# A change to a kernel

A Trainium2 kernel in raw Bass. Each change is traced through the code before it is run; then its result is given, and at the end why.

## The inputs

From the reference program:

~~~python
D_MODEL = 1024
BATCH = 1
SEQ = 512
DEPTH = 2
HEAD_DIM = 64
N_HEADS = D_MODEL // HEAD_DIM
BRANCH_WIDTH = N_HEADS * HEAD_DIM
N_MIXERS = 2
DILATED_PAIRS = ((128, 1), (512, 4), (2048, 16))
N_DIL_GROUPS = len(DILATED_PAIRS)
T5_BUCKETS = 32
T5_MAX_DISTANCE = 1024
GRID_W = 64
NA_ROWS = 8
NA_COLS = 16
NA_COL_BLOCK = 16
NA_SLAB = NA_COL_BLOCK + NA_COLS
RMS_EPS = 1e-6
NEG_INF = -1e30
N_A_LAYERS = (DEPTH + N_MIXERS - 1) // N_MIXERS
N_B_LAYERS = DEPTH // N_MIXERS
A_IN_COLS = N_DIL_GROUPS * 3 * BRANCH_WIDTH + BRANCH_WIDTH
B_IN_COLS = 4 * BRANCH_WIDTH
DEPTH_2 = 1
RWKV_HEADS = 8
RWKV_HEAD_DIM = 64
RWKV_WIDTH = RWKV_HEADS * RWKV_HEAD_DIM
DECAY_LORA = 64
ICLR_LORA = 64
GN_EPS = 64e-5
ATT_HEADS = 8
ATT_HEAD_DIM = 64
ATT_WIDTH = ATT_HEADS * ATT_HEAD_DIM
KV_LATENT = 128
IDX_HEADS = 8
IDX_HEAD_DIM = 64
TOPK_MAX = 256
Q_BLOCK = 128
NUM_BUCKETS = 32
MAX_DISTANCE = 128
NORM_EPS = 1e-6
N_SHIFT = 3 * RWKV_WIDTH + DECAY_LORA + ICLR_LORA
def setup_inputs(seed=0):
    out = dict(first_inputs(seed))
    for name, value in second_inputs(seed + 1).items():
        if name != "x":
            out[name + "_2"] = value
    return out
def setup_inputs(seed=0):
    import zlib
    import numpy as np
    out = dict(_drawn_inputs(seed))
    spreads = {}
    factors = {'norm_gain': 8.0,
     'a_q_gain': 8.0,
     'a_k_gain': 8.0,
     't5_bias': 8.0,
     'b_q_gain': 8.0,
     'b_k_gain': 8.0,
     'b_rpb': 7.016,
     'ada_b_2': 5.012,
     'norm_g_2': 4.584,
     'w2_2': 7.31,
     'a0_2': 2.811,
     'k_k_2': 49.984,
     'k_a_2': 4.95,
     'lnx_g_2': 64.0,
     'lnx_b_2': 200.0,
     'kv_norm_g_2': 24.944,
     'w_uk_2': 3.067,
     'rel_bias_2': 42.914,
     'w0_2': 3.783}
    for name, (base, spread) in spreads.items():
        noise = np.random.default_rng([zlib.crc32(name.encode()), seed]).standard_normal(out[name].shape)
        drawn = base * np.exp(spread * noise) if base else spread * noise
        out[name] = __import__('jax').numpy.asarray(drawn.astype(out[name].dtype))
    for name, factor in factors.items():
        out[name] = (out[name] * factor).astype(out[name].dtype)
    return out
~~~

## The kernel

This version passes the check below. Parts that the changes do not touch are left out, as marked.

~~~python
from contextlib import ExitStack
import numpy as np
import concourse.bass as bass
from concourse import mybir
F32 = mybir.dt.float32
F32R = mybir.dt.float32r
ALU = mybir.AluOpType
ACT = mybir.ActivationFunctionType
P = 128
SEQ = 512
D = 1024
KT = D // P
# ... lines 13 to 18 left out
BH = 3
# ... lines 20 to 32 left out
CH = 64
LINE = 16
NCH = SEQ // CH
# ... lines 36 to 72 left out
        half, exact = T5_BUCKETS // 2, T5_BUCKETS // 4
# ... lines 74 to 108 left out
    T.held = []
    nc.all_engine_barrier()
def col(tile, k):
    return tile[:, k:k + 1]
def stage_in(nc, T, I):
    with ExitStack() as ctx:
        sb = lambda n, s: ctx.enter_context(nc.sbuf_tensor(n, s, F32))
        sem = lambda n: T.sem(n)
        ps_t = ctx.enter_context(nc.psum_tensor("si_turn", [P, 2, 512], F32))
        ps_rows = ctx.enter_context(nc.psum_tensor("si_rows", [P, 5, 512], F32))
        ps_ss = ctx.enter_context(nc.psum_tensor("si_ss", [P, 512], F32))
# ... lines 120 to 127 left out
        s_turn, s_kept = sem("si_turned"), sem("si_kept")
# ... lines 129 to 131 left out
        s_ng, s_acc = sem("si_norm_gains"), sem("si_squares_added")
        s_sq, s_ss, s_ln, s_eps = sem("si_sq"), sem("si_ss"), sem("si_ln"), sem("si_eps")
        sq = sb("si_sq_x", [P, 2, SEQ])
# ... lines 135 to 226 left out
def add_square(nc, dve, T, sq, squared, added, k):
    dve.wait_ge(squared, k + 1)
    if k >= 2:
        dve.wait_ge(added, k - 1)
    nc.vector.tensor_tensor(T.rn[:, :], T.rn[:, :], sq[:, k % 2, :], ALU.add).then_inc(added, 1)
# ... lines 232 to 235 left out
def attention_layer(nc, T, I, L):
# ... lines 237 to 252 left out
    X, Y, HH, HL = L.x, L.y, T.HH, T.HL
# ... lines 254 to 290 left out
    with ExitStack() as ctx:
        sb = lambda n, s: ctx.enter_context(nc.sbuf_tensor(f"{name}_{n}", s, F32))
        pb = lambda n, s: ctx.enter_context(nc.psum_tensor(f"{name}_{n}", s, F32))
        rb = lambda n, s: ctx.enter_context(nc.sbuf_tensor(f"{name}_{n}", s, F32R))
        sem = lambda n: T.sem(f"{name}_{n}")
# ... lines 296 to 300 left out
        sq = sb("sq", [P, 2, SEQ])
        sqh, sql = rb("sq_high", [P, SEQ]), rb("sq_low", [P, SEQ])
        gtmp = sq[:, 0, :]
        rn = sb("rn", [P, SEQ])
        bias = sb("bias", [P, BH, L.bias_cols])
# ... lines 306 to 331 left out
        ps_ss = pb("ss", [P, 512])
        s_small = sem("gains_in")
# ... lines 334 to 340 left out
        s_g, s_acc = sem("gains_ready"), sem("squares_added")
        s_proj, s_pf = sem("projected"), sem("proj_free")
        s_sq, s_ss, s_ln, s_r = sem("squared"), sem("sum_sq"), sem("ln"), sem("r")
# ... lines 344 to 350 left out
        s_y = sem("y_kept")
# ... lines 352 to 373 left out
        def _(pe):
# ... lines 375 to 428 left out
            def turn(t, h):
                A, r = 2 * t + h, t % ROWS
                pe.wait_ge(s_pn, A + 1)
                n = len(L.chunks[r])
                if t:
                    pe.wait_ge(s_y, t)
                if L.bank_per_head:
                    if t:
                        pe.wait_ge(s_pbk if h else s_pa, t)
                elif A:
                    pe.wait_ge(s_pa, A)
                    pe.wait_ge(s_pbk, A)
                for c in range(n):
                    bank, c0 = L.turn_at(h, c)
                    mm = nc.tensor.transpose(ps_pt[:, bank, c0:c0 + P], probs[:, h, c * P:(c + 1) * P], T.ident)
                    if c == L.act_chunks(h, n) - 1:
                        mm.then_inc(s_Ta, 1)
                    elif c == n - 1:
                        mm.then_inc(s_Tb, 1)
# ... lines 448 to 539 left out
        def _(act):
# ... lines 541 to 544 left out
            def split_high(b):
# ... lines 546 to 548 left out
                nc.scalar.activation(wh[:, slot_of(b), :, :], raw[:, n % RAW, :, :], ACT.Copy).then_inc(s_wh, 1)
            split_high(order[0])
            for k in range(KT):
                act.wait_ge(s_ht, k + 1)
                nc.scalar.activation(HH[:, k, :], logits[:, k % 2, 0:SEQ], ACT.Copy).then_inc(s_hh, 1)
# ... lines 554 to 559 left out
            def inv_norm(p, u):
                n = NQK * p + u
                act.wait_ge(s_ss, n + 1)
                if n:
                    act.wait_ge(s_pf, UNITS * p + u if u else UNITS * (p - 1) + NQK)
                nc.scalar.activation(rn[:, :], ps_ss[:, :], ACT.Ln, scale=1.0 / HD, bias=T.eps[:, 0:1]).then_inc(s_ln, 1)
                act.wait_ge(s_ln, n + 1)
                nc.scalar.activation(rn[:, :], rn[:, :], ACT.Exp, scale=-0.5).then_inc(s_r, 1)
            def after_projection(p, u):
                act.wait_ge(s_proj, UNITS * p + u + 1)
                if u < NQK:
# ... lines 571 to 575 left out
                    nc.scalar.activation(sq[:, u % 2, :], ps_proj[:, (UNITS * p + u) % 2, :], ACT.Square).then_inc(s_sq, 1)
                    act.wait_ge(s_sq, n + 1)
                    if n:
                        act.wait_ge(s_ss, n)
                    nc.scalar.activation(sqh[:, :], sq[:, u % 2, :], ACT.Copy).then_inc(s_sqh, 1)
                if u == GATE:
# ... lines 582 to 584 left out
                    nc.scalar.activation(gtmp, ps_proj[:, (UNITS * p + u) % 2, :], ACT.Exp, scale=-1.0).then_inc(s_ge, 1)
                for b in feed[p, u]:
                    split_high(b)
            def exps(t, h):
# ... lines 589 to 596 left out
                nc.scalar.activation(into[:, h, 0:n], logits[:, h, 0:n], ACT.Exp, scale=-1.0,
                                     bias=col(peak, 2 * h + 1), accum_out=col(total, h)).then_inc(s_exp, 1)
                if r == ROWS - 1 and 2 * p + h + BH < HEADS:
                    load_bias(2 * p + h + BH)
            def y_high(k):
                act.wait_ge(s_y, 4 * (k + 1))
                if k == 0:
                    act.wait_ge(s_proj, UNITS * PAIRS)
                nc.scalar.activation(HH[:, k, :], Y[:, k, :], ACT.Copy).then_inc(s_yh, 1)
            def act_normal(t, h):
# ... lines 607 to 611 left out
                nc.scalar.activation(probs[:, h, 0:n], raw_probs[:, h, 0:n], ACT.Copy, scale=col(inv, h)).then_inc(s_pn, 1)
            def keep_pt(t, h):
# ... lines 614 to 621 left out
                nc.scalar.activation(pt[:, h, 0:n, :], ps_pt[:, bank, c0:c0 + n * P].rearrange("p (c n) -> p c n", n=P),
                                     ACT.Copy).then_inc(s_pa, 1)
            def load_ada(n):
                act.dma_start(ada_w[:, n % ADA_SLOTS, :], ada[:, n // 3, n % 3, :]).then_inc(s_ada[n % ADA_SLOTS], 16)
            if L.masked:
                act.wait_ge(s_cin, 32)
                nc.scalar.activation(cact[:, :], cvec[:, :], ACT.Exp, scale=-1.0).then_inc(s_ce, 1)
# ... lines 629 to 677 left out
            for m in range(KT):
# ... lines 679 to 683 left out
                if m >= 3:
                    act.wait_ge(s_acc, m - 2)
                nc.scalar.activation(sq[:, m % 2, :] if m else T.rn[:, :], L.x_out[:, m, :], ACT.Square).then_inc(s_nsq, 1)
            act.wait_ge(s_nss, 1)
            nc.scalar.activation(T.rn[:, :], ps_ss[:, :], ACT.Ln, scale=1.0 / D, bias=T.eps[:, 0:1]).then_inc(s_nln, 1)
            act.wait_ge(s_nln, 1)
            nc.scalar.activation(T.rn[:, :], T.rn[:, :], ACT.Exp, scale=-0.5).then_inc(s_nr, 1)
        @block.gpsimd
        def _(pool):
# ... lines 693 to 707 left out
            def after_unit(p, u):
                if u < NQK:
                    n = NQK * p + u
                    pool.wait_ge(s_sqh, n + 1)
                    nc.gpsimd.tensor_tensor(sql[:, :], sq[:, u % 2, :], sqh[:, :], ALU.subtract).then_inc(s_sql, 1)
# ... lines 713 to 733 left out
        def _(dve):
# ... lines 735 to 737 left out
            for k in range(KT):
                if k >= 2:
                    dve.wait_ge(s_h, k - 1)
                nc.vector.scalar_tensor_tensor(out=logits[:, k % 2, 0:SEQ], in0=X[:, k, :], scalar=col(ngain, k),
                                               in1=T.rn[:, :], op0=ALU.mult, op1=ALU.mult).then_inc(s_ht, 1)
# ... lines 743 to 745 left out
            dve.wait_ge(s_small, 16 * 2 * NQK)
            for n in range(0, NQK, 2):
                nc.vector.tensor_scalar(col(gains, n), col(gains, n), HD ** -0.5, None, ALU.mult).then_inc(s_g, 1)
            dve.wait_ge(s_g, G)
            def take(p, u):
# ... lines 751 to 753 left out
                if u < NQK:
                    dve.wait_ge(s_r, NQK * p + u + 1)
# ... lines 756 to 777 left out
            def soft_peak(t, h):
# ... lines 779 to 788 left out
                first, last = col(peak, 2 * h), col(peak, 2 * h + 1)
                for n, (banks, c0, w, l0, b0) in enumerate(segs):
# ... lines 791 to 793 left out
                    nc.vector.tensor_tensor_reduce(
                        logits[:, h, l0:l0 + w], ps_s[:, banks[h], c0[h]:c0[h] + w], bias[:, head % BH, b0:b0 + w], -1.0,
                        HUGE if n == 0 else first, ALU.add, ALU.min,
                        last if final else first).then_inc(s_l2 if final else s_l1, 1)
            def invert(t, h):
# ... lines 799 to 802 left out
                nc.vector.reciprocal(col(inv, h), col(total, h)).then_inc(s_rc, 1)
            def normal(t, h):
# ... lines 805 to 808 left out
                nc.vector.tensor_scalar(probs[:, h, 0:n], probs[:, h, 0:n], col(inv, h), None, ALU.mult).then_inc(s_pn, 1)
# ... lines 810 to 821 left out
            def keep_y(t):
# ... lines 823 to 825 left out
                nc.vector.tensor_tensor(Y[:, p, r * P:(r + 1) * P][:, ::-1], ps_pt[:, bank, c0:c0 + P],
                                        gate[:, p % 2, r * P:(r + 1) * P][:, ::-1], ALU.mult).then_inc(s_y, 1)
# ... lines 828 to 855 left out
            def add_ada(n):
                dve.wait_ge(s_ada[n % ADA_SLOTS], 16 * (n // ADA_SLOTS + 1))
                rows, into = ada_w[:, n % ADA_SLOTS, :], ada_sum[:, n % 3, :]
                if n < 3:
                    dve.wait_ge(s_c, 3)
                    nc.vector.tensor_scalar(into, rows, col(cact, 0), None, ALU.mult).then_inc(s_as, 1)
# ... lines 862 to 989 left out
S_PLAN = [(kind, TILE0[kind] + j, C_COLS[kind] + j * P) for kind in ("q", "wdad", "pr", "pk", "pv")
          for j in range(1 if kind == "wdad" else 4)]
def modulated_projections(nc, T, I):
    X, HH, HL = T.X0, T.HH, T.HL
    with ExitStack() as ctx:
        sb = lambda n, s: ctx.enter_context(nc.sbuf_tensor(f"m_{n}", s, F32))
        pb = lambda n, s: ctx.enter_context(nc.psum_tensor(f"m_{n}", s, F32))
        sem = lambda n: T.sem(f"m_{n}")
# ... lines 998 to 1006 left out
        sq = sb("sq", [P, 1, SEQ])
        rn = sb("rn", [P, SEQ])
        latg = sb("latg", [P, 1])
        ps_mod, ps_wi = pb("mod", [P, 512]), pb("wi", [P, 512])
        ps = pb("proj", [P, 2, 512])
        ps_ss = pb("ss", [P, 512])
# ... lines 1013 to 1016 left out
        s_proj, s_take = sem("projected"), sem("taken")
# ... lines 1018 to 1021 left out
        plan = []
        for kind in ("ckv", "ki", "qi"):
# ... lines 1024 to 1055 left out
        def _(pe):
            for u in range(NU):
# ... lines 1058 to 1070 left out
                if u >= 2:
                    pe.wait_ge(s_take, u - 1)
# ... lines 1073 to 1078 left out
                if plan[u][0] == "ckv":
                    pe.wait_ge(s_lsq, 1)
                    nc.tensor.matmul(ps_ss[:, :], T.ones, sq[:, 0, :], start=True, stop=True).then_inc(s_lss, 1)
        @block.scalar
        def _(act):
            nc.scalar.preload_act_table_set(LN_EXP_SET)
            def split_high(u):
# ... lines 1086 to 1088 left out
                nc.scalar.activation(wh[:, u % SPLIT, :, :], ring.at(u), ACT.Copy).then_inc(s_wh, 1)
            split_high(0)
            for k in range(KT):
                act.wait_ge(s_ht, k + 1)
                hk = ht[:, k % 2, :]
                nc.scalar.activation(hk, hk, ACT.Identity, bias=T.mod[:, k:k + 1]).then_inc(s_hf, 1)
                act.wait_ge(s_hf, k + 1)
                nc.scalar.activation(HH[:, k, :], hk, ACT.Copy).then_inc(s_hh, 1)
# ... lines 1097 to 1100 left out
            nc.scalar.activation(wwh[:, :, :], wwi[:, :, :], ACT.Copy).then_inc(s_wi, 1)
            for u, (kind, tile) in enumerate(plan):
                if u >= 1 and u - 1 + SPLIT < NU:
                    split_high(u - 1 + SPLIT)
                if kind == "ckv":
                    act.wait_ge(s_proj, u + 1)
                    nc.scalar.activation(sq[:, 0, :], ps[:, u % 2, :], ACT.Square).then_inc(s_lsq, 1)
                    act.wait_ge(s_lss, 1)
                    act.wait_ge(s_ht, KT)
                    nc.scalar.activation(rn[:, :], ps_ss[:, :], ACT.Ln, scale=1.0 / P, bias=T.eps[:, 0:1]).then_inc(s_nln, 1)
                    act.wait_ge(s_nln, 1)
                    nc.scalar.activation(rn[:, :], rn[:, :], ACT.Exp, scale=-0.5).then_inc(s_lr, 1)
# ... lines 1113 to 1125 left out
        def _(dve):
# ... lines 1127 to 1142 left out
            for u, (kind, tile) in enumerate(plan):
# ... lines 1144 to 1150 left out
                if kind == "ckv":
                    dve.wait_ge(s_lr, 1)
                    nc.vector.scalar_tensor_tensor(out=out, in0=src, scalar=latg[:, 0:1], in1=rn[:, :], op0=ALU.mult,
                                                   op1=ALU.mult).then_inc(s_take, 1)
                elif kind == "qi":
                    dve.wait_ge(s_proj, u + 1)
                    nc.vector.tensor_copy(v(out)[:, :, ::-1], v(src)).then_inc(s_take, 1)
                else:
                    dve.wait_ge(s_proj, u + 1)
                    nc.vector.tensor_copy(out, src).then_inc(s_take, 1)
TOPK = 128
REMOVED = -3e38
def sparse_attention(nc, T, I):
# ... lines 1164 to 1169 left out
    with ExitStack() as ctx:
        sb = lambda n, s: ctx.enter_context(nc.sbuf_tensor(f"s_{n}", s, F32))
        pb = lambda n, s: ctx.enter_context(nc.psum_tensor(f"s_{n}", s, F32))
        sem = lambda n: T.sem(f"s_{n}")
# ... lines 1174 to 1180 left out
        now, before = sb("now", [P, 2, SEQ]), T.Y[:, 2:4, :]
# ... lines 1182 to 1195 left out
        s_S, s_l, s_exp, s_rc, s_pn, s_T, s_pt, s_O, s_y = (
            sem(n) for n in ("scores", "logits", "probs", "inv", "probs_normal", "turned", "pt", "o", "y_kept"))
# ... lines 1198 to 1201 left out
        plan = S_PLAN
# ... lines 1203 to 1214 left out
        half = lambda h: slice(h * HD, (h + 1) * HD)
# ... lines 1216 to 1235 left out
        def _(pe):
# ... lines 1237 to 1269 left out
            def turn(t, h):
                pe.wait_ge(s_pn, 2 * t + h + 1)
                if t:
                    pe.wait_ge(s_pt, 2 * (t - 1) + h + 1)
                for c in range(t // HP + 1):
                    mm = nc.tensor.transpose(ps_pt[:, h, c * P:(c + 1) * P], probs[:, h, c * P:(c + 1) * P], T.ident)
                mm.then_inc(s_T, 1)
            def apply_v(t):
                i, j = divmod(t, HP)
                pe.wait_ge(s_pt, 2 * t + 2)
                if t >= 2:
                    pe.wait_ge(s_y, t - 1)
# ... lines 1282 to 1310 left out
        def _(act):
            nc.scalar.preload_act_table_set(LN_EXP_SET)
            def split_high(u):
# ... lines 1314 to 1316 left out
                nc.scalar.activation(wh[:, u % SPLIT, :, :], wraw[:, u % RAW, :, :], ACT.Copy).then_inc(s_wh, 1)
            def take(u):
                kind, tile, _ = plan[u]
                src = ps_p[:, u % 2, :]
                act.wait_ge(s_proj, u + 1)
                if kind == "q":
                    v = lambda a: a.rearrange("p (r j) -> p r j", j=P)
                    nc.scalar.activation(v(T.tile(tile))[:, :, ::-1], v(src), ACT.Copy, scale=HD ** -0.5).then_inc(s_pt_k, 1)
                else:
# ... lines 1326 to 1332 left out
                    nc.scalar.activation(before[:, n % 2, 1:SEQ], src[:, 0:SEQ - 1], ACT.Copy,
                                         scale=col(mu, tile)).then_inc(s_pt_k, 1)
                if u + SPLIT < NU:
                    split_high(u + SPLIT)
            def keep_pt(t, h):
# ... lines 1338 to 1341 left out
                nc.scalar.activation(pt[h][:, 0:w, :], ps_pt[:, h, 0:w * P].rearrange("p (c n) -> p c n", n=P),
                                     ACT.Copy).then_inc(s_pt, 1)
            def exps(t, h):
                w = (t // HP + 1) * P
                act.wait_ge(s_l, 2 * t + h + 1)
                nc.scalar.activation(probs[:, h, 0:w], logits[:, h, 0:w], ACT.Exp, scale=-1.0, bias=col(peak, h),
                                     accum_out=col(total, h)).then_inc(s_exp, 1)
            def divide(t, h):
                w = (t // HP + 1) * P
                act.wait_ge(s_rc, 2 * t + h + 1)
                nc.scalar.activation(probs[:, h, 0:w], probs[:, h, 0:w], ACT.Copy, scale=col(inv, h)).then_inc(s_pn, 1)
            split_high(0)
            for n in range(8):
# ... lines 1355 to 1357 left out
                nc.scalar.activation(dst, src, ACT.Copy).then_inc(s_kvk, 1)
# ... lines 1359 to 1433 left out
        def _(dve):
# ... lines 1435 to 1468 left out
            def soft_peak(t, h):
                i, j = divmod(t, HP)
                w = (i + 1) * P
                if i == 0:
                    bias = table[:, 2 * j + h, 512 - w:512]
                else:
                    dve.wait_ge(s_bm, 2 * (t - HP) + h + 1)
                    bias = bm[:, h, 0:w]
# ... lines 1477 to 1479 left out
                nc.vector.tensor_tensor_reduce(logits[:, h, 0:w], ps_s[:, h, 0:w], bias, -1.0, HUGE, ALU.add, ALU.min,
                                               col(peak, h)).then_inc(s_l, 1)
            def invert(t, h):
# ... lines 1483 to 1485 left out
                nc.vector.reciprocal(col(inv, h), col(total, h)).then_inc(s_rc, 1)
            def keep_y(t):
                i, j = divmod(t, HP)
                dve.wait_ge(s_O, t + 1)
                nc.vector.tensor_copy(T.Y[:, 4 + j, i * P:(i + 1) * P][:, ::-1], ps_o[:, t % 2, 0:P]).then_inc(s_y, 1)
# ... lines 1491 to 1511 left out
def recurrent(nc, T, I):
# ... lines 1513 to 1524 left out
    BANKS = 4
# ... lines 1526 to 1529 left out
    with ExitStack() as ctx:
        sb = lambda n, s: ctx.enter_context(nc.sbuf_tensor(f"r_{n}", s, F32))
        pb = lambda n, s: ctx.enter_context(nc.psum_tensor(f"r_{n}", s, F32))
        sem = lambda n: T.sem(f"r_{n}")
        am = sb("am", [P, 3, SEQ])
        bm, km, bhm, khm = (sb(n, [P, 2, SEQ]) for n in ("bm", "km", "bhm", "khm"))
        mt, X, Z = (sb(n, [P, NCH, CH]) for n in ("mt", "x", "z"))
# ... lines 1537 to 1550 left out
        ps_c, ps_y, ps_e, ps_g = pb("c", [P, 512]), pb("y", [P, 512]), pb("e", [P, 512]), pb("g", [P, 512])
        s_masks, s_geps = sem("masks"), sem("geps")
        s_m = sem("matrix")
        s_take = {"v": sem("taken_v"), "s": sem("taken_s")}
# ... lines 1555 to 1560 left out
        POOL = ["sq", "ka", "k", "l_after", "am", "km", "bhm", "khm", "rt", "bonus"]
        pooled = lambda p, name: len(POOL) * p + POOL.index(name) + 1
        SCAL = ["kq", "e_w", "e_a", "ln_a", "sig_a", "ln_s", "inv_s", "e_before", "e_neg", "dwc", "e_l", "e_after",
                "r_weighted"]
        scaled = lambda p, name: len(SCAL) * p + SCAL.index(name) + 1
        VECT = ["one_w", "floor", "sig_w", "scan", "l_before", "kk", "b", "bm", "bonus"]
        veced = lambda p, name: len(VECT) * p + VECT.index(name) + 1
        PROD = ["w", "a", "ss", "bonus"]
# ... lines 1569 to 1571 left out
        AT = {0: ["first"], 1: ["sigma0"], 2: ["squares", "sigma1"], 3: ["sigma2", "root"], 4: ["sigma3"], 5: ["scan"],
              6: ["kk", "before"], 7: ["whole"], 8: ["b"], 9: ["bm"], 11: ["after"], 13: ["weighted"], 18: ["bonus"]}
        GN_AT = {10: ["mean"], 12: ["centre"], 14: ["variance"], 16: ["scale"]}
# ... lines 1575 to 1582 left out
        def taken(p, name, half):
# ... lines 1584 to 1586 left out
            return s_take[e], per[e] * p + ahead + half + 1
# ... lines 1588 to 1598 left out
        def _(pe):
            def prepare(p, part):
                if part == "first":
                    if p:
                        pe.wait_ge(s_ev, veced(p - 1, "bonus"))
                        pe.wait_ge(s_es, scaled(p - 1, "e_a"))
# ... lines 1605 to 1613 left out
                if part == "squares":
                    pe.wait_ge(s_es, scaled(p, "e_w"))
                    pe.wait_ge(s_pl, pooled(p, "sq"))
# ... lines 1617 to 1621 left out
            def matrices(p, i, half):
                name = STEPS[i][0]
                n = step_no(p, name, half)
                bank = ps_m[n % BANKS]
                d, d3 = p % 2, p % 3
                if n >= BANKS:
                    j = n - BANKS
# ... lines 1629 to 1655 left out
                for q in range(4):
                    c = 4 * half + q
                    cs = chunk(c)
                    for h in range(2):
# ... lines 1660 to 1677 left out
                        elif name[0] == "z":
                            mm = nc.tensor.matmul(out, ml[s, int(name[1]) - 1, c, :], X[s, c, :], **flags)
# ... lines 1680 to 1734 left out
            def group_norm(p, part):
                if part == "mean":
                    pe.wait_ge(s_yk, NCH * (p + 1))
                    if p + 3 < NP:
                        pe.wait_ge(s_es, scaled(p + 3, "e_a"))
# ... lines 1740 to 1745 left out
            prepare(0, "first")
# ... lines 1747 to 1765 left out
        def _(pool):
# ... lines 1767 to 1778 left out
            def prepare(p, name):
                d = p % 2
                if name == "sq":
                    pool.wait_ge(s_es, scaled(p, "kq"))
# ... lines 1783 to 1785 left out
                if name == "ka":
                    pool.wait_ge(s_es, scaled(p, "sig_a"))
# ... lines 1788 to 1794 left out
                if name == "l_after":
                    pool.wait_ge(s_ev, veced(p, "scan"))
                    pool.wait_ge(s_e, made(p, "ss"))
# ... lines 1798 to 1800 left out
                if name == "am":
                    pool.wait_ge(s_ev, veced(p, "kk"))
                    pool.wait_ge(s_es, scaled(p, "e_before"))
# ... lines 1804 to 1806 left out
                if name in ("km", "bhm", "khm"):
                    if name == "km":
                        pool.wait_ge(s_pl, pooled(p, "k"))
                        pool.wait_ge(s_es, scaled(p, "e_neg"))
                        if p >= 2:
                            pool.wait_ge(s_m, HB * NS * (p - 1))
                    if name == "bhm":
                        pool.wait_ge(s_es, scaled(p, "e_after"))
# ... lines 1815 to 1819 left out
                if name == "bonus":
                    pool.wait_ge(s_es, scaled(p, "r_weighted"))
# ... lines 1822 to 1826 left out
            for p in range(NP):
                nxt = lambda name: prepare(p + 1, name) if p + 1 < NP else None
                if p:
                    nxt("sq")
# ... lines 1831 to 1837 left out
                if p == 0:
                    nxt("sq")
# ... lines 1840 to 1848 left out
        def _(act):
            nc.scalar.preload_act_table_set(LN_EXP_SET)
            def prepare(p, part):
                e = lambda out, x, f, **k: nc.scalar.activation(out, x, f, **k).then_inc(s_es, 1)
                if part == "first":
# ... lines 1854 to 1856 left out
                    e(t[3][:, :], T.rw[:, PK + p, :], ACT.Copy, scale=vec[:, KK, p:p + 1])
# ... lines 1858 to 1861 left out
                    e(t[0][:, :], ps_e[:, :], ACT.Exp, scale=-1.0, bias=vec[:, W0, p:p + 1])
# ... lines 1863 to 1865 left out
                    e(t[2][:, :], ps_g[:, :], ACT.Exp, scale=-1.0, bias=vec[:, A0, p:p + 1])
                if part == "sigma0":
                    act.wait_ge(s_es, scaled(p, "e_a"))
                    e(t[2][:, :], t[2][:, :], ACT.Ln, bias=T.ones[:, 0:1])
                    act.wait_ge(s_es, scaled(p, "ln_a"))
                    e(t[2][:, :], t[2][:, :], ACT.Exp, scale=-1.0)
                if part == "root":
                    act.wait_ge(s_ev, veced(p, "floor"))
                    e(t[5][:, :], t[5][:, :], ACT.Ln)
                    act.wait_ge(s_es, scaled(p, "ln_s"))
                    e(t[5][:, :], t[5][:, :], ACT.Exp, scale=-0.5)
                if part == "whole":
# ... lines 1878 to 1880 left out
                    e(dwc[:, p % 3, :], by_chunk(t[1][:, :])[:, :, CH - 1], ACT.Exp, scale=-C0)
                    e(rt[:, p % 3, :], t[1][:, :], ACT.Exp, scale=-C0)
                if part == "before":
                    act.wait_ge(s_ev, veced(p, "l_before"))
                    e(t[6][:, :], t[6][:, :], ACT.Exp, scale=-C0)
                    e(t[0][:, :], t[1][:, :], ACT.Exp, scale=C0)
                if part == "after":
                    act.wait_ge(s_pl, pooled(p, "l_after"))
                    e(t[4][:, :], t[4][:, :], ACT.Exp, scale=-C0)
                if part == "weighted":
                    act.wait_ge(s_pl, pooled(p, "am"))
                    e(t[6][:, :], T.rw[:, PR + p, :], ACT.Copy, scale=vec[:, RK, p:p + 1])
            def take(p, i, half):
# ... lines 1894 to 1899 left out
                src = by_chunk(ps_m[n % BANKS][:, 0:4 * CH])
# ... lines 1901 to 1910 left out
                nc.scalar.activation(out, src, ACT.Copy).then_inc(s_take["s"], 1)
            def keep_w(p, c):
# ... lines 1913 to 1916 left out
                nc.scalar.activation(w1[:, c % 2, :], ps_c[:, 0:CH], ACT.Copy, scale=-1.0).then_inc(s_wk, 1)
            def keep_y(p, c):
                n = NCH * p + c
                act.wait_ge(s_ym, n + 1)
                nc.scalar.activation(T.Y[:, p, chunk(c)], ps_y[:, 0:CH], ACT.Copy).then_inc(s_yk, 1)
# ... lines 1922 to 1926 left out
            def group_norm(p, part):
                if part == "mean":
# ... lines 1929 to 1931 left out
                    nc.scalar.activation(gn[:, 0, :], ps_g[:, :], ACT.Copy, scale=1.0 / HD).then_inc(s_gs, 1)
                if part == "centre":
                    act.wait_ge(s_gp, 3 * p + 1)
                    nc.scalar.activation(gn[:, 1, :], T.Y[:, p, :], ACT.Square).then_inc(s_gs, 1)
                if part == "variance":
                    act.wait_ge(s_gn, 2 * p + 2)
                    act.wait_ge(s_geps, 1)
                    nc.scalar.activation(gn[:, 0, :], ps_g[:, :], ACT.Ln, scale=1.0 / HD, bias=geps[:, 0:1]).then_inc(s_gs, 1)
                    act.wait_ge(s_gs, 4 * p + 3)
                    nc.scalar.activation(gn[:, 0, :], gn[:, 0, :], ACT.Exp, scale=-0.5).then_inc(s_gs, 1)
            for x in ("first", "sigma0", "root", "before", "whole", "after", "weighted"):
# ... lines 1943 to 1961 left out
        def _(dve):
            def prepare(p, part):
                v = nc.vector
                if part[:5] == "sigma":
                    n = int(part[5])
                    if n == 0:
                        dve.wait_ge(s_es, scaled(p, "e_w"))
# ... lines 1969 to 1972 left out
                if part == "root":
                    dve.wait_ge(s_e, made(p, "ss"))
# ... lines 1975 to 1977 left out
                if part == "scan":
                    dve.wait_ge(s_ev, veced(p, "sig_w"))
                    dve.wait_ge(s_piece, (SIG - 1) * (p + 1))
                    if p:
                        dve.wait_ge(s_pl, pooled(p - 1, "l_after"))
                        dve.wait_ge(s_es, scaled(p - 1, "e_l"))
# ... lines 1984 to 1990 left out
                if part == "kk":
                    dve.wait_ge(s_es, scaled(p, "inv_s"))
                    dve.wait_ge(s_pl, pooled(p, "sq"))
# ... lines 1994 to 1998 left out
                if part == "bm":
                    dve.wait_ge(s_ev, veced(p, "b"))
                    dve.wait_ge(s_es, scaled(p, "e_neg"))
# ... lines 2002 to 2008 left out
            def take(p, i, half):
# ... lines 2010 to 2013 left out
                bank = ps_m[n % BANKS]
# ... lines 2015 to 2018 left out
                done = s_take["v"]
                if name == "m0":
                    nc.vector.tensor_tensor(X[:, cs, :], src, wide(pairs_t), ALU.mult).then_inc(done, 1)
                    dve.wait_ge(*taken(p, "m0", half))
                    nc.vector.tensor_tensor(X[:, cs, :], X[:, cs, :], wide(eye), ALU.add).then_inc(s_x0, 1)
# ... lines 2024 to 2031 left out
                elif name[0] == "x":
                    nc.vector.tensor_tensor(X[:, cs, :], src, X[:, cs, :], ALU.add).then_inc(done, 1)
# ... lines 2034 to 2059 left out
            def group_norm(p, part):
# ... lines 2061 to 2064 left out
                if part == "scale":
# ... lines 2066 to 2088 left out
            for c, phase in PHASES:
                carry(NP - 1, c, phase)
                if phase == "w" and c in (1, 4):
                    group_norm(NP - 2, "centre" if c == 1 else "scale")
            for x in ("centre", "scale"):
                group_norm(NP - 1, x)
def merge(nc, T, I, out):
    X, HH, HL, Y = T.X0, T.HH, T.HL, T.Y
    BANKS = 6
    SPLIT = 3
    with ExitStack() as ctx:
        sb = lambda n, s: ctx.enter_context(nc.sbuf_tensor(f"f_{n}", s, F32))
        pb = lambda n, s: ctx.enter_context(nc.psum_tensor(f"f_{n}", s, F32))
        sem = lambda n: T.sem(f"f_{n}")
        rb = lambda n, s: ctx.enter_context(nc.sbuf_tensor(f"f_{n}", s, F32R))
        wt = sb("wt", [P, 3, KT, P])
        wh, wl = rb("w_high", [P, SPLIT, KT, P]), rb("w_low", [P, SPLIT, KT, P])
        YH, YL = rb("y_high", [P, KT, SEQ]), rb("y_low", [P, KT, SEQ])
        MH, ML = rb("merged_high", [P, KT, SEQ]), rb("merged_low", [P, KT, SEQ])
        e = sb("e", [P, 2, SEQ])
# ... lines 2109 to 2125 stand in the diff
        w_in = I["w_in_2"][0].rearrange("(k p) n -> p k n", p=P)
        w_o = I["w_o_2"][0].rearrange("(k p) n -> p k n", p=P)
        pa = I["w_pa_2"][0].rearrange("(k p) n -> p k n", p=P)
        pbw = I["w_pb_2"][0].rearrange("(k p) n -> p k n", p=P)
        blocks, plan = [], []
        def block_of(*pieces):
            blocks.append(list(pieces))
            return len(blocks) - 1
        for j in range(8):
            c0 = (C_COLS["za"] + j * P) if j < 4 else (C_COLS["zb"] + (j - 4) * P)
            plan.append(("z", j, block_of((whole, w_in[:, :, c0:c0 + P])), range(KT), (HH, HL)))
        for m in range(KT):
            cols = slice(m * P, (m + 1) * P)
            for n, base in enumerate((C_COLS["ga"], C_COLS["gb"])):
                plan.append(("g", n, block_of((whole, w_in[:, :, base + m * P:base + (m + 1) * P])), range(KT), (HH, HL)))
            b = block_of((lambda w: w[:, 0:4, :], pa[:, :, cols]), (lambda w: w[:, 4:8, :], pbw[:, :, cols]))
            plan.append(("branch", 0, b, range(0, 4), (YH, YL)))
            plan.append(("branch", 1, b, range(4, 8), (YH, YL)))
        for m in range(KT):
            plan.append(("out", m, block_of((whole, w_o[:, :, m * P:(m + 1) * P])), range(KT), (MH, ML)))
        ring = Ring(nc, T, "f", wt, blocks)
        last_use = {b: n for n, (_, _, b, _, _) in enumerate(plan)}
        gated = [n for n, u in enumerate(plan) if u[0] in "zg"]
        block = ctx.enter_context(nc.Block())
        @block.sync
        def _(sp):
            for b in range(len(blocks)):
                if b >= ring.slots:
                    sp.wait_ge(s_wl, b - ring.slots + 1)
                ring.load(sp, b)
# ... lines 2156 to 2166 stand in the diff
                    pe.wait_ge(s_take, n - BANKS + 1)
                if kind == "branch":
                    pe.wait_ge(s_yl, KT)
                for k in ks:
                    if kind == "out":
                        pe.wait_ge(s_ml, k + 1)
# ... lines 2173 to 2188 stand in the diff
            def split_high(b):
                ring.wait(act, b)
                if b >= SPLIT:
                    act.wait_ge(s_proj, last_use[b - SPLIT] + 1)
                nc.scalar.activation(wh[:, b % SPLIT, :, :], ring.at(b), ACT.Copy).then_inc(s_wh, 1)
            for b in range(SPLIT):
                split_high(b)
            for n, (kind, j, b, *_) in enumerate(plan):
                if kind in "zg":
                    i = gated.index(n)
                    act.wait_ge(s_proj, n + 1)
                    if i >= 2:
                        if i - 2 < 8:
                            act.wait_ge(s_step, 2 * (i - 1))
                        else:
                            act.wait_ge(s_take, gated[i - 2] + 1)
                    nc.scalar.activation(e[:, i % 2, :], ps[n % BANKS][:, :], ACT.Exp, scale=-1.0).then_inc(s_exp, 1)
                if kind == "z" and j:
                    act.wait_ge(s_y, j)
                    nc.scalar.activation(YH[:, j - 1, :], Y[:, j - 1, :], ACT.Copy).then_inc(s_yh, 1)
                if kind == "g" and n == 8:
                    act.wait_ge(s_y, KT)
                    nc.scalar.activation(YH[:, KT - 1, :], Y[:, KT - 1, :], ACT.Copy).then_inc(s_yh, 1)
                if kind == "g" and j == 0 and n > 8:
                    m = (n - 8) // 4 - 1
                    act.wait_ge(s_m, m + 1)
                    nc.scalar.activation(MH[:, m, :], msum[:, m % 2, :], ACT.Copy).then_inc(s_mh, 1)
                if kind == "out" and j == 0:
                    act.wait_ge(s_m, KT)
                    nc.scalar.activation(MH[:, KT - 1, :], msum[:, (KT - 1) % 2, :], ACT.Copy).then_inc(s_mh, 1)
                if last_use[b] == n and b + SPLIT < len(blocks):
                    split_high(b + SPLIT)
            for k in range(KT):
                act.wait_ge(s_take, len(plan) - KT + k + 1)
                if k >= 3:
# ... lines 2224 to 2232 stand in the diff
                pool.wait_ge(s_wh, b + 1)
                nc.gpsimd.tensor_tensor(wl[:, b % SPLIT, :, :], ring.at(b), wh[:, b % SPLIT, :, :],
                                        ALU.subtract).then_inc(s_wl, 1)
            def merged_low(m):
                pool.wait_ge(s_mh, m + 1)
                nc.gpsimd.tensor_tensor(ML[:, m, :], msum[:, m % 2, :], MH[:, m, :], ALU.subtract).then_inc(s_ml, 1)
            for b in range(SPLIT):
                split_low(b)
            for n, (kind, j, b, *_) in enumerate(plan):
                if kind == "z" and j:
                    pool.wait_ge(s_yh, j)
                    nc.gpsimd.tensor_tensor(YL[:, j - 1, :], Y[:, j - 1, :], YH[:, j - 1, :], ALU.subtract).then_inc(s_yl, 1)
                if kind == "g" and n == 8:
# ... lines 2246 to 2248 left out
                if kind == "g" and j == 0 and n > 8:
                    merged_low((n - 8) // 4 - 1)
                if kind == "branch" and j == 1:
                    m = (n - 8) // 4
                    if last_use[b] == n and b + SPLIT < len(blocks):
                        split_low(b + SPLIT)
                    pool.wait_ge(s_take, 8 + 4 * m + 4)
                    nc.gpsimd.tensor_tensor(msum[:, m % 2, :], part[:, 0, :], part[:, 1, :], ALU.add).then_inc(s_m, 1)
                    if m == KT - 1:
                        merged_low(m)
                elif last_use[b] == n and b + SPLIT < len(blocks):
# ... lines 2260 to 2265 stand in the diff
                    i = gated.index(n)
                    dve.wait_ge(s_exp, i + 1)
                    ei = e[:, i % 2, :]
                    nc.vector.tensor_scalar(ei, ei, 1.0, None, ALU.add).then_inc(s_step, 1)
                    dve.wait_ge(s_step, 2 * i + 1 if i < 8 else 8 + i + 1)
                    if kind == "z":
                        if i:
                            dve.wait_ge(s_y, i)
                        nc.vector.reciprocal(sig[:, 0, :], ei).then_inc(s_step, 1)
                        dve.wait_ge(s_step, 2 * i + 2)
                        nc.vector.tensor_tensor(sig[:, 1, :], sig[:, 0, :], src, ALU.mult).then_inc(s_take, 1)
                        dve.wait_ge(s_take, n + 1)
                        nc.vector.tensor_tensor(Y[:, j, :], Y[:, j, :], sig[:, 1, :], ALU.mult).then_inc(s_y, 1)
                    else:
                        dve.wait_ge(s_y, KT)
                        dve.wait_ge(s_take, n)
                        nc.vector.reciprocal(sig[:, j, :], ei).then_inc(s_take, 1)
                elif kind == "branch":
                    m = (n - 8) // 4
                    dve.wait_ge(s_proj, n + 1)
                    dve.wait_ge(s_take, n - 1)
                    if m:
                        dve.wait_ge(s_m, m)
                    nc.vector.tensor_tensor(part[:, j, :], src, sig[:, j, :], ALU.mult).then_inc(s_take, 1)
                else:
# ... lines 2291 to 2308 stand in the diff
    I["scr_c"] = nc.dram_tensor("scr_c", [8, C_REL], F32, kind="Internal").ap()
    with ExitStack() as ctx:
        sb = lambda n, s: ctx.enter_context(nc.sbuf_tensor(n, s, F32))
        T = Space()
        T.held = []
        def sem(name):
            T.held.append(nc.alloc_semaphore(name=name))
            return T.held[-1]
        T.sem = sem
        T.stored = nc.alloc_semaphore(name="stored")
        T.s_kvw, T.s_tab = nc.alloc_semaphore(name="kv_weights"), nc.alloc_semaphore(name="rel_table")
        T.s_rvec = nc.alloc_semaphore(name="rwkv_vectors")
        T.s_wr = [nc.alloc_semaphore(name=f"sparse_w{i}") for i in range(S_RAW)]
        T.consts = sb("consts", [P, CONST_COLS["all"][1]])
        part = lambda n: T.consts[:, CONST_COLS[n][0]:CONST_COLS[n][0] + CONST_COLS[n][1]]
        T.ident, T.ones, T.pair_ones = part("ident"), part("ones"), part("pair_ones")
        T.X0, T.Y = sb("X0", [P, KT, SEQ]), sb("Y", [P, KT, SEQ])
        T.HH, T.HL = (ctx.enter_context(nc.sbuf_tensor(n, [P, KT, SEQ], F32R)) for n in ("h_high", "h_low"))
        T.pair_ones_r = ctx.enter_context(nc.sbuf_tensor("pair_ones_r", [P, P], F32R))[:, :]
        T.eps = sb("eps", [P, LINE])
        T.norm_gain = sb("norm_gain", [P, 4, KT])
        T.rn = sb("rn", [P, SEQ])
        T.mod_lines = sb("mod", [P, 2 * LINE])
        T.mod, T.wi = T.mod_lines[:, 0:MODS], sb("wi", [P, 2 * LINE])
        T.causal = part("causal")
# ... lines 2334 to 2354 left out
def kernel(**inputs):
# ... lines 2356 to 2361 left out
    for name, a in {**inputs, **SHAPE_CONSTANTS}.items():
        a = _np.ascontiguousarray(a)
        arrays[f"in_{name}_dram"] = a
        I[name] = nc.dram_tensor(f"in_{name}_dram", a.shape, _mybir.dt.from_np(a.dtype), kind="ExternalInput").ap()
    out = nc.dram_tensor("out_0_dram", (1, SEQ, D), F32, kind="ExternalOutput").ap()
# ... lines 2367 to 2369 left out
~~~

## The check

Each version is built for the chip and then run in the instruction-level simulator with its race detector on. The run must end, and the outputs must be finite and agree with the reference within bounds. A version can fail by a data race, a semaphore race, a deadlock, NaN or inf, wrong values, a read of memory that it has not written, or a refusal by the build. The simulator fills memory that was never written with NaN and refuses most reads of bytes that still belong to an earlier tile.

## Change 1, to the kernel above

~~~diff
--- before.py
+++ after.py
@@ -2109,17 +2109,19 @@
         sig = sb("sig", [P, 2, SEQ])
         part = sb("part", [P, 2, SEQ])
         msum = sb("msum", [P, 2, SEQ])
-        sq, rn = sb("sq", [P, 2, SEQ]), sb("rn", [P, SEQ])
+        sq, rn = sb("sq", [P, 2, SEQ]), sb("rn", [P, 4])
+        scaled = sb("scaled", [P, 2, SEQ])
         fg = sb("fg", [P, KT])
         otok = Y[:, :, :].rearrange("p (r h) n -> p r (h n)", r=4)
         ps = [pb(f"p{n}", [P, 512]) for n in range(BANKS)]
-        ps_ss = pb("ss", [P, 512])
+        ps_ss, ps_t = pb("ss", [P, 512]), pb("turned", [P, 512])
         s_small = sem("small")
         s_proj, s_exp, s_step, s_take = sem("projected"), sem("exp"), sem("step"), sem("taken")
         s_y, s_m = sem("gated"), sem("merged")
         s_wh, s_wl, s_yh, s_yl, s_mh, s_ml = (
             sem(n) for n in ("w_high", "w_low", "y_high", "y_low", "merged_high", "merged_low"))
         s_acc = sem("squares_added")
+        s_norm = [sem("normal_dve"), sem("normal_act")]
         s_sq, s_ss, s_ln, s_r, s_o, s_turn, s_tok = (
             sem(n) for n in ("sq", "ss", "ln", "r", "o", "turned", "token_major"))
         s_out = T.stored
@@ -2156,11 +2158,28 @@
             with nc.allow_non_contiguous_dma(reason="per-feature gains, once"):
                 sp.dma_start(fg[:, :], I["final_g_2"].rearrange("(k p) -> p k", p=P)).then_inc(s_small, 16)
             for r in range(4):
-                sp.wait_ge(s_tok, 2 * r + 2)
+                sp.wait_ge(s_norm[r % 2], r // 2 + 1)
                 sp.dma_start(out[0, r * P:(r + 1) * P, :], otok[:, r, :]).then_inc(s_out, 16)
             sp.wait_ge(s_out, 64)
         @block.tensor
         def _(pe):
+            def turn(k):
+                pe.wait_ge(s_o, k + 1)
+                if k:
+                    pe.wait_ge(s_tok, k)
+                for r in range(4):
+                    mm = nc.tensor.transpose(ps_t[:, r * P:(r + 1) * P], scaled[:, k % 2, r * P:(r + 1) * P], T.ident)
+                mm.then_inc(s_turn, 1)
+            def sum_tokens(x, k, first):
+                if first:
+                    pe.wait_ge(s_acc, k)
+                else:
+                    pe.wait_ge(s_sq, k + 1)
+                for r in range(4):
+                    mm = nc.tensor.matmul(ps_ss[:, r:r + 1], x[:, r * P:(r + 1) * P], T.ones[:, 0:1], start=first,
+                                          stop=not first)
+                if not first:
+                    mm.then_inc(s_ss, 1)
             for n, (kind, j, b, ks, (rh, rl)) in enumerate(plan):
                 pe.wait_ge(s_wl, b + 1)
                 if n >= BANKS:
@@ -2173,16 +2192,11 @@
                     mm = split_product(nc, ps[n % BANKS][:, :], wh[:, b % SPLIT, k, :], wl[:, b % SPLIT, k, :],
                                        rh[:, k, :], rl[:, k, :], k == ks[0], k == ks[-1])
                 mm.then_inc(s_proj, 1)
-            pe.wait_ge(s_acc, KT - 1)
-            nc.tensor.matmul(ps_ss[:, :], T.ones, T.rn[:, :], start=True, stop=True).then_inc(s_ss, 1)
-            pe.wait_ge(s_o, KT)
-            for n in range(8):
-                r, half = n // 2, n % 2
-                if n >= BANKS:
-                    pe.wait_ge(s_tok, n - BANKS + 1)
-                for q in range(4):
-                    mm = nc.tensor.transpose(ps[n % BANKS][:, q * P:(q + 1) * P], X[:, 4 * half + q, r * P:(r + 1) * P], T.ident)
-                mm.then_inc(s_turn, 1)
+                if kind == "out" and j:
+                    turn(j - 1)
+            turn(KT - 1)
+            sum_tokens(T.rn[:, :], KT - 2, True)
+            sum_tokens(sq[:, (KT - 1) % 2, :], KT - 1, False)
         @block.scalar
         def _(act):
             nc.scalar.preload_act_table_set(LN_EXP_SET)
@@ -2224,9 +2238,13 @@
                     act.wait_ge(s_acc, k - 2)
                 nc.scalar.activation(sq[:, k % 2, :] if k else T.rn[:, :], X[:, k, :], ACT.Square).then_inc(s_sq, 1)
             act.wait_ge(s_ss, 1)
-            nc.scalar.activation(rn[:, :], ps_ss[:, :], ACT.Ln, scale=1.0 / D, bias=T.eps[:, 0:1]).then_inc(s_ln, 1)
+            nc.scalar.activation(rn[:, :], ps_ss[:, 0:4], ACT.Ln, scale=1.0 / D, bias=T.eps[:, 0:1]).then_inc(s_ln, 1)
             act.wait_ge(s_ln, 1)
             nc.scalar.activation(rn[:, :], rn[:, :], ACT.Exp, scale=-0.5).then_inc(s_r, 1)
+            act.wait_ge(s_r, 1)
+            act.wait_ge(s_tok, KT)
+            for r in (1, 3):
+                nc.scalar.activation(otok[:, r, :], otok[:, r, :], ACT.Copy, scale=col(rn, r)).then_inc(s_norm[1], 1)
         @block.gpsimd
         def _(pool):
             def split_low(b):
@@ -2260,6 +2278,10 @@
                     split_low(b + SPLIT)
         @block.vector
         def _(dve):
+            def keep_token_major(k):
+                dve.wait_ge(s_turn, k + 1)
+                nc.vector.tensor_copy(otok[:, :, k * P:(k + 1) * P],
+                                      ps_t[:, :].rearrange("p (r n) -> p r n", r=4)).then_inc(s_tok, 1)
             for n, (kind, j, *_) in enumerate(plan):
                 src = ps[n % BANKS][:, :]
                 if kind in "zg":
@@ -2291,18 +2313,22 @@
                     dve.wait_ge(s_proj, n + 1)
                     nc.vector.scalar_tensor_tensor(out=X[:, j, :], in0=src, scalar=T.mod[:, 2 * KT + j:2 * KT + j + 1],
                                                    in1=X[:, j, :], op0=ALU.mult, op1=ALU.add).then_inc(s_take, 1)
+                    dve.wait_ge(s_take, n + 1)
+                    if j == 0:
+                        dve.wait_ge(s_small, 16)
+                        dve.wait_ge(s_y, KT)
+                    if j >= 2:
+                        dve.wait_ge(s_turn, j - 1)
+                    nc.vector.tensor_scalar(scaled[:, j % 2, :], X[:, j, :], col(fg, j), None, ALU.mult).then_inc(s_o, 1)
                     if j >= 2:
                         add_square(nc, dve, T, sq, s_sq, s_acc, j - 1)
-            add_square(nc, dve, T, sq, s_sq, s_acc, KT - 1)
-            dve.wait_ge(s_take, len(plan))
+                    if j:
+                        keep_token_major(j - 1)
+            keep_token_major(KT - 1)
             dve.wait_ge(s_r, 1)
-            dve.wait_ge(s_small, 16)
-            for k in range(KT):
-                nc.vector.scalar_tensor_tensor(out=X[:, k, :], in0=X[:, k, :], scalar=col(fg, k), in1=rn[:, :],
-                                               op0=ALU.mult, op1=ALU.mult).then_inc(s_o, 1)
-            for n in range(8):
-                dve.wait_ge(s_turn, n + 1)
-                nc.vector.tensor_copy(otok[:, n // 2, n % 2 * 512:(n % 2 + 1) * 512], ps[n % BANKS][:, :]).then_inc(s_tok, 1)
+            dve.wait_ge(s_tok, KT)
+            for r in (0, 2):
+                nc.vector.tensor_scalar(otok[:, r, :], otok[:, r, :], col(rn, r), None, ALU.mult).then_inc(s_norm[0], 1)
 def build(nc, I, out):
     I["scr_a"] = nc.dram_tensor("scr_a", [HEADS, A_ROWS * REL], F32, kind="Internal").ap()
     I["scr_b"] = nc.dram_tensor("scr_b", [HEADS, 8, B_Y, 8], F32, kind="Internal").ap()
~~~

### Trace

1. The diff, hunk by hunk.
 - Tiles: `rn` shrinks from [P, SEQ] to [P, 4]; `scaled` [P, 2, SEQ] is new; the PSUM tile `turned` (`ps_t`) is new; `s_norm` is a new pair of semaphores.
 - Sync: each output DMA waits on `s_norm[r % 2]` instead of `s_tok`.
 - PE: `turn(k)` transposes `scaled` into `ps_t`; `sum_tokens` writes `ps_ss[:, r:r+1]`; the old sum and the eight-bank transposes go.
 - PE loop: `turn(j - 1)` follows product j; a last `turn` and two `sum_tokens` calls close the stream.
 - ACT: Ln reads `ps_ss[:, 0:4]`; ACT scales `otok` rows 1 and 3.
 - DVE: `keep_token_major` copies `ps_t` to `otok`; the gain goes into `scaled`; `add_square(KT - 1)` goes; DVE scales rows 0 and 2.

2. PSUM and SBUF room. The banks are `ps` 6, `ps_ss` 1 and `ps_t` 1, so 8 of 8, with each [P, 512] fp32 tile being 2 KiB. In SBUF `scaled` adds 4096 bytes and `rn` gives back 2032, about 2 KiB of growth. The whole total includes `T.consts`, whose width is set in left-out lines, so it cannot be formed. The banks fit exactly.

3. The loop of PE and DVE: can it lock? DVE trip j needs `s_proj` for out j, then for j >= 2 `dve.wait_ge(s_turn, j - 1)`, then makes `scaled`, then `keep_token_major(j - 1)` waits `s_turn` >= j.
 - j = 0: DVE makes scaled 0 (`s_o` = 1). PE goes on to product 1 with no turn.
 - j = 1: PE finishes product 1, then `turn(0)` waits `s_o` 1, met. DVE makes scaled 1, then keeps 0 after `s_turn` 1 (`s_tok` = 1).
 - j = 4: DVE waits `s_turn` 3, which is `turn(2)`, issued after product 3. PE `turn(3)` waits `s_o` 4 and `s_tok` 3, both from DVE trip 3. DVE then keeps 3.
 - j = 7: `turn(6)` needs `s_o` 7 and `s_tok` 6 from trip 6. After the loop `turn(7)` needs `s_o` 8 and `s_tok` 7, both from trip 7.
 Inside the trip, `add_square(j - 1)` waits `s_sq` j; ACT square j-1 needs `s_take` of out j-1 and, from k = 3, `s_acc` k-2. At j = 7, square 6 needs `s_acc` 4, reached in trip 5. Every wait is met by an earlier trip, so the loop runs.

4. Are the slots of `scaled` and `ps_t` overwritten too early? Slot j % 2 of `scaled` was read by `turn(j - 2)`, whose last transpose makes `s_turn` j-1; that is the awaited value, and the Trainium skill's TensorE page states that matmuls complete in program order. `ps_t` is rewritten by `turn(k)` after `s_tok` k, which `keep_token_major(k - 1)` raises. Both are closed.

5. Does `otok` overwrite `Y` while it is still read? `otok` views `Y` as [P, 4, 1024], and copy k touches columns k*128 to k*128+127 of each row block. DVE's own last gating write is covered by `dve.wait_ge(s_y, KT)` at j == 0. Pool's `YL` subtract is the last reader; PE waits `s_yl` KT at every branch unit before any turn, and the first copy waits on a turn. Pool's subtract itself waited on ACT's `YH`. The readers are finished.

6. Gain and X: `dve.wait_ge(s_take, n + 1)` separates the write of `X[:, j, :]` from its read, and `dve.wait_ge(s_small, 16)` covers `fg`. The removed block held these waits; both return at j == 0 or per trip.

7. The counts of the squares. `add_square(1)` through `add_square(6)` bring `s_acc` to 6. `sum_tokens(T.rn, 6, True)` waits for 6. The last square, k = 7, sits in slot 1, written after `s_acc` 5, and `sum_tokens(sq[:, 1, :], 7, False)` waits `s_sq` 8. The dropped `add_square(7)` is thus meant to be replaced by accumulation in PSUM. Ordering holds; the accumulation needs its own trace.

8. The accumulation in `ps_ss`. The call is `nc.tensor.matmul(ps_ss[:, r:r + 1], x[:, r * P:(r + 1) * P], T.ones[:, 0:1], start=first, stop=not first)`. Each output is 128 partitions by one fp32 column, and all four columns share one bank and all four quadrants. The Trainium skill's PSUM page says that a first matmul clears the written bits of the whole 2 KiB bank on the quadrants it writes, leaving the data, and that a later matmul without that flag overwrites where the bit is clear.
 - First pass, `start=True`: r = 0 clears the bank and sets bit 0. r = 1 clears the bank, so bit 0 is lost, and sets bit 1. r = 2 leaves only bit 2. r = 3 leaves only bit 3.
 - Second pass, `start=False`: r = 0 finds bit 0 clear and overwrites the sum of tiles 0 to 6 with the squares of tile 7 alone, then sets bit 0. r = 1 and r = 2 do the same. r = 3 finds its bit set and adds.
 Could another line set the bits between the passes? PE issues nothing between the two calls, and ACT and DVE writes do not change the bits. Nothing rescues columns 0 to 2.

9. What follows: `rn` columns 0, 1 and 2 hold 1/sqrt of the sum over 128 features divided by D = 1024, where 1024 features were due. For features of similar size the sum is about one eighth, so the factor is about 2.8 times too large. It scales output rows 0 to 383; rows 384 to 511 come out right. The sum of squares plus `T.eps` remains positive, so Ln is finite.

10. The tail. ACT reads `ps_ss[:, 0:4]` after `s_ss` 1, raised by the last matmul, so all four columns are written. `rn` Exp waits on `s_ln`; ACT and DVE both wait `s_r` 1 and `s_tok` 8 before scaling disjoint rows. The DMA waits are r = 0: `s_norm[0]` >= 1, r = 1: `s_norm[1]` >= 1, r = 2 and 3: >= 2; each semaphore has one incrementing engine. Operands are SBUF fp32 with a [P, 1] scalar, legal on both engines. No race appears.

11. Weighing: slots, counts and ends are ordered, so the run should finish without a race. The lost bits in `ps_ss` occur on every schedule and, by the PSUM page, raise no error on the chip. The forecast is a finished run with finite outputs, wrong by a large factor in three quarters of the tokens.

Verdict before the run: it gives wrong values (chance of passing: 4 in 100).

### Result

The version deadlocked.

~~~text
DeadlockException: Deadlock detected!
simulate(): machine quiescent with 21 timeline(s) still parked — deadlock:
  core 0 I-17686: parked on SemWait { wait: SyncWait { sync_type: semaphore, id: 121, ant_name: Some("f_normal_dve"), wait_mode: sem_ge_imm, wait_value: Some(1), wait_reg: None }, receive_overhead_ns: 0 }
  core 0 I-18703: parked on SemWait { wait: SyncWait { sync_type: semaphore, id: 129, ant_name: Some("f_token_major"), wait_mode: sem_ge_imm, wait_value: Some(2), wait_reg: None }, receive_overhead_ns: 29 }
  core 0 I-19104: parked on SemWait { wait: SyncWait { sync_type: semaphore, id: 108, ant_name: Some("f_projected"), wait_mode: sem_ge_imm, wait_value: Some(45), wait_reg: None }, receive_overhead_ns: 8 }
[cut]
~~~

## Trying a fix

The message, cut after three waits, parks sync on `f_normal_dve` 1, PE on `f_token_major` 2 and ACT on `f_projected` 45. PE is in `turn(2)`, after out product 3 (n = 43, count 44). ACT is in `split_high(39)`, whose predecessor block 36 is last used at n = 44. ACT issues all squares after that loop, so `s_sq` cannot reach 2. DVE trip 2 therefore stops in `add_square(1)`, before `keep_token_major(1)`, leaving `s_tok` at 1. The new `keep_token_major(j - 1)` behind `add_square` closes the cycle, which step 3 overlooked. The copy must precede the square. Separately, step 8's lost bits in `ps_ss` need each column's two matmuls adjacent, before the next column clears the bank.

~~~diff
--- before.py
+++ after.py
@@ -2171,14 +2171,11 @@
                     mm = nc.tensor.transpose(ps_t[:, r * P:(r + 1) * P], scaled[:, k % 2, r * P:(r + 1) * P], T.ident)
                 mm.then_inc(s_turn, 1)
-            def sum_tokens(x, k, first):
-                if first:
-                    pe.wait_ge(s_acc, k)
-                else:
-                    pe.wait_ge(s_sq, k + 1)
+            def sum_tokens(x, y):
+                pe.wait_ge(s_acc, KT - 2)
+                pe.wait_ge(s_sq, KT)
                 for r in range(4):
-                    mm = nc.tensor.matmul(ps_ss[:, r:r + 1], x[:, r * P:(r + 1) * P], T.ones[:, 0:1], start=first,
-                                          stop=not first)
-                if not first:
-                    mm.then_inc(s_ss, 1)
+                    nc.tensor.matmul(ps_ss[:, r:r + 1], x[:, r * P:(r + 1) * P], T.ones[:, 0:1], start=True, stop=False)
+                    mm = nc.tensor.matmul(ps_ss[:, r:r + 1], y[:, r * P:(r + 1) * P], T.ones[:, 0:1], start=False, stop=True)
+                mm.then_inc(s_ss, 1)
             for n, (kind, j, b, ks, (rh, rl)) in enumerate(plan):
                 pe.wait_ge(s_wl, b + 1)
@@ -2196,6 +2193,5 @@
                     turn(j - 1)
             turn(KT - 1)
-            sum_tokens(T.rn[:, :], KT - 2, True)
-            sum_tokens(sq[:, (KT - 1) % 2, :], KT - 1, False)
+            sum_tokens(T.rn[:, :], sq[:, (KT - 1) % 2, :])
         @block.scalar
         def _(act):
@@ -2321,8 +2317,8 @@
                         dve.wait_ge(s_turn, j - 1)
                     nc.vector.tensor_scalar(scaled[:, j % 2, :], X[:, j, :], col(fg, j), None, ALU.mult).then_inc(s_o, 1)
+                    if j:
+                        keep_token_major(j - 1)
                     if j >= 2:
                         add_square(nc, dve, T, sq, s_sq, s_acc, j - 1)
-                    if j:
-                        keep_token_major(j - 1)
             keep_token_major(KT - 1)
             dve.wait_ge(s_r, 1)
~~~

Trip 2 now raises `s_tok` to 2 before it waits for a square. `turn(2)` and product 4 follow, `s_proj` reaches 45, ACT leaves its loop and the squares flow. Each `ps_ss` column completes before the next bit clear, and cleared bits leave its data. Both inputs are awaited at `s_acc` 6 and `s_sq` 8, with `s_ss` still raised once. No space is added. The left-out lines are a small remaining risk, so a pass is likely. Chance of passing: 88 in 100.

The patched version passed the check.

The run confirms that the patched version ends and agrees with the reference; it was not run on a chip. The new order cures the lock, but neither of the two repairs was tested alone. "The copy must precede the square" is too strong: by the code, issuing each square inside ACT's plan loop, in its own product's trip, would also break the cycle. Nor does `ps_ss` "need" adjacent pairs: `start=True` on the first matmul alone, with `stop=True` on the last alone, would do. The sum over `T.rn` no longer runs ahead of the last square.

## Why change 1 failed

The rule comes from the code's in-order streams: a wait holds back everything behind it on its engine. The Trainium skill's page on debugging hangs lists an unsatisfiable set of semaphore waits as a cause, so a chip would hang too. Before the change PE made no turn between products; its last product waited for an `s_take` that DVE supplies before the first `add_square`, so the late squares held up no product.

The trace in hindsight. Step 3 went wrong. It noted "ACT square j-1 needs `s_take` of out j-1 and, from k = 3, `s_acc` k-2" and concluded "Every wait is met by an earlier trip, so the loop runs." It checked the square's own waits but not its place on ACT's queue.

Step 11's finished run with finite outputs, and the verdict of wrong values, were therefore false. Step 1's "eight-bank transposes" is a slip: the removed code made eight groups of transposes through the six banks of `ps`, and nothing rests on it. Step 8's fault, four `start=True` matmuls into one bank, agrees with the skill's PSUM page, but the failing run stopped before reaching it, so its effect was never shown by a run. The patched version does not have it: each column's `start=True` matmul is followed at once by the one that accumulates.

To carry over. When a change makes an engine wait on work that depends on another engine's results, or that stands behind a wait for them, check where that other engine issues them in its own stream, and what waits stand ahead of them there.
